# A change to a kernel

A Trainium2 kernel in raw Bass. Each change is traced through the code before it is run; then its result is given, and at the end why.

## The inputs

From the reference program:

~~~python
D_MODEL = 1024
BATCH = 1
SEQ = 256
DEPTH = 1
DEC_BATCH = 1
DEC_SEQ = 1024
PAST_LEN = 512
GRID_W = 64
HEAD_DIM = 64
ATTN_SCALE = HEAD_DIM ** -0.5
EPS = 1e-6
NA_HEADS = 8
NA_WIDTH = NA_HEADS * HEAD_DIM
NA_KH = 8
NA_KW = 16
NA_QCB = 16
NA_KCB = 32
NA_NCB = GRID_W // NA_QCB
WA_Q_HEADS = 8
WA_KV_HEADS = 2
WA_GROUP = WA_Q_HEADS // WA_KV_HEADS
WA_WIDTH = WA_Q_HEADS * HEAD_DIM
WA_KV_WIDTH = WA_KV_HEADS * HEAD_DIM
WINDOW = 128
WA_BLOCK = 128
ROPE_HALF = HEAD_DIM // 2
ROPE_BASE = 10000.0
IN_SPLITS = (NA_WIDTH, NA_WIDTH, NA_WIDTH, NA_WIDTH,
             WA_WIDTH, WA_KV_WIDTH, WA_KV_WIDTH, WA_WIDTH,
             D_MODEL, D_MODEL)
D_IN = 4 * NA_WIDTH + 2 * WA_WIDTH + 2 * WA_KV_WIDTH + 2 * D_MODEL
kernel_name = "hybrid_natten_swa_diffusion_step"
_drawn_inputs = setup_inputs
def setup_inputs(seed: int = 0) -> dict:
    key = jax.random.key(seed)
    ks = jax.random.split(key, 20)
    f32 = jnp.float32
    nrm = lambda k, shp, s: jax.random.normal(k, shp, f32) * s
    return {
        "x_prompt": nrm(ks[0], (BATCH, SEQ, D_MODEL), 1.0),
        "x_sample": nrm(ks[1], (DEC_BATCH, DEC_SEQ, D_MODEL), 1.0),
        "cache_a_k": nrm(ks[2], (DEC_BATCH, DEPTH, PAST_LEN, NA_HEADS, HEAD_DIM), 1.0),
        "cache_a_v": nrm(ks[3], (DEC_BATCH, DEPTH, PAST_LEN, NA_HEADS, HEAD_DIM), 1.0),
        "cache_b_k": nrm(ks[4], (DEC_BATCH, DEPTH, PAST_LEN, WA_KV_HEADS, HEAD_DIM), 1.0),
        "cache_b_v": nrm(ks[5], (DEC_BATCH, DEPTH, PAST_LEN, WA_KV_HEADS, HEAD_DIM), 1.0),
        "c": nrm(ks[6], (DEC_BATCH, D_MODEL), 1.0),
        "c_ctx": nrm(ks[7], (D_MODEL,), 1.0),
        "w_ada": nrm(ks[8], (DEPTH, D_MODEL, 3 * D_MODEL), D_MODEL ** -0.5),
        "b_ada": nrm(ks[9], (DEPTH, 3 * D_MODEL), 0.02),
        "w_in": nrm(ks[10], (DEPTH, D_MODEL, D_IN), D_MODEL ** -0.5),
        "rpb_a": nrm(ks[11], (DEPTH, NA_HEADS, 2 * NA_KH - 1, 2 * NA_KW - 1), 0.1),
        "sink_b": nrm(ks[12], (DEPTH, WA_Q_HEADS), 0.5),
        "w_br_a": nrm(ks[13], (DEPTH, NA_WIDTH, D_MODEL), NA_WIDTH ** -0.5),
        "w_br_b": nrm(ks[14], (DEPTH, WA_WIDTH, D_MODEL), WA_WIDTH ** -0.5),
        "w_out": nrm(ks[15], (DEPTH, D_MODEL, D_MODEL), D_MODEL ** -0.5),
        "final_norm_g": 1.0 + nrm(ks[16], (D_MODEL,), 0.02),
    }
def setup_inputs(seed=0):
    import zlib
    import numpy as np
    out = dict(_drawn_inputs(seed))
    spreads = {}
    factors = {'cache_a_k': 3.364,
     'cache_a_v': 3.015,
     'cache_b_k': 3.808,
     'cache_b_v': 3.406,
     'rpb_a': 64.0,
     'sink_b': 28.856,
     'final_norm_g': 8.197}
    for name, (base, spread) in spreads.items():
        noise = np.random.default_rng([zlib.crc32(name.encode()), seed]).standard_normal(out[name].shape)
        drawn = base * np.exp(spread * noise) if base else spread * noise
        out[name] = __import__('jax').numpy.asarray(drawn.astype(out[name].dtype))
    for name, factor in factors.items():
        out[name] = (out[name] * factor).astype(out[name].dtype)
    return out
~~~

## The kernel

This version passes the check below. Parts that the changes do not touch are left out, as marked.

~~~python
from contextlib import ExitStack
import numpy as np
import concourse.bass as bass
from concourse import mybir
F32 = mybir.dt.float32
# ... lines 6 to 11 stand in the diff
P = 128
D = 1024
KD = D // P
LAT, PROMPT = 1024, 256
TOK = LAT + PROMPT
# ... lines 17 to 29 left out
PAIRS = 4
EPS = 1e-6
QSCALE = -(HD ** -0.5)
KEY_SCALE = HD ** -0.5
BIG = 1e30
VH = 10
GROUPS = [(0, 512), (512, 512), (1024, 256)]
GATE_BLOCKS = 24
GPP = 3
# ... lines 39 to 41 left out
UNITS = [UNITS9] * (PAIRS - 1) + [UNITS10] * (PAIRS + 1)
UNIT0 = [sum(len(u) for u in UNITS[:p]) for p in range(2 * PAIRS + 1)]
ENDS = [[max(i for i, u in enumerate(units) if u[0] == b) + 1 for b in range(3)] for units in UNITS]
STEPS = 9
SAMPLES = STEPS - 1
NT = 7
SILU_BLOCKS = 8
def is_silu(p, u):
    return p * GPP + UNITS[p][u][0] < SILU_BLOCKS
def silus(units):
    every = [is_silu(p, u) for p in range(2 * PAIRS) for u in range(len(UNITS[p]))]
    return sum(every[:units])
# ... lines 54 to 59 stand in the diff
            mm = eng.matmul(out, lhs(a, k), rhs(b, k), start=(k == 0 and i == 0), stop=(k == n_k - 1 and i == 2))
    return mm
def front(nc, io, block, left, right, right_later, ident, scol, hm, hm_raw, wv, wkb, wt, wraw, craw, w_in, w_hi, w_lo, most):
    def sem(name):
        return nc.alloc_semaphore(name=name)
# ... lines 65 to 71 left out
    junk = left["junk"]
    spare = vout[:, :, :].rearrange("p a b -> p (a b)")
# ... lines 74 to 85 left out
    HW = VH * HD // 2
# ... lines 87 to 93 left out
    COLS = 2 * P
# ... lines 95 to 109 left out
    vmax, cst, ones = most["vmax"], most["cst"], most["ones"]
# ... lines 111 to 486 left out
    def _(dve):
# ... lines 488 to 616 left out
        for c in range(2):
            dve.tensor_tensor(grow[:, c * 512:(c + 1) * 512], t_ps[0:2, c, :], brow[c], ALU.add).then_inc(g_row, 1)
# ... lines 619 to 621 left out
def pairs(nc, io, block, hm, ident, wt, wraw, craw, w_in, w_hi, w_lo, tiles, own, counts, earlier_stage, branch, earlier_sums=None, f=None):
    A = branch == "a"
    def sem(name):
        return nc.alloc_semaphore(name=f"{name}_{branch}")
    q1, q2, kk, kc, ost, otmp = (tiles[n] for n in ("q1", "q2", "kk", "kc", "ost", "otmp"))
    pr = [tiles["pr"], tiles["pr2"]]
    gst = craw[:, :].rearrange("p (u c) -> p u c", u=2)
    mn, nm, mx, den, rden = (tiles[n] for n in ("mn", "nm", "mx", "den", "rden"))
# ... lines 630 to 635 stand in the diff
    VB = TOK // P
    vraw, v16, vc16 = (own[n] for n in ("vraw", "v16", "vc16"))
# ... lines 638 to 640 left out
    else:
        band, raw, swp, cos, sin = (own[n] for n in ("band", "raw", "swp", "cos", "sin"))
        rot = tiles["rot_b"]
    PROJ = 2 if A else 1
# ... lines 645 to 647 left out
    if A:
        SPLITS = [(3, 0, 1), (4, 0, 3), (2, 1, 5), (0, 1, 7), (1, 1, STEPS)]
        READY = [BEFORE - 1, BEFORE, BEFORE - 2, BEFORE + 1, BEFORE + 2]
    else:
        SPLITS = [(2, 0, 0), (3, 0, 2), (0, 1, 5), (1, 1, STEPS)]
# ... lines 653 to 674 left out
     pv_done, ot_done, o_done, d_done, g_done, proj_done, xa, xd, m1_done, den_done) = (counts[n] for n in COUNTS)
# ... lines 676 to 690 left out
    sink_in, kk_in = counts["sink_in"], [counts["kk_in0"], counts["kk_in1"]]
    base = 0 if A else PAIRS
    def split_at(n, p):
        at = SPLITS[n][2]
# ... lines 695 to 743 left out
    def weighted(pe, p, s):
# ... lines 745 to 748 left out
            pe.wait_ge(c_split, loads(p) * 3 + 3)
        for landed in xh_in + xl_in:
# ... lines 751 to 756 stand in the diff
        elif s == 0:
            work = [(v16[:, BLOCKS + kb], lambda part, kb=kb: turned_prompt(part, n, kb), 0, 4) for kb in range(2)]
        else:
            h = (s - 1) // 4 if A else 0
            work = [(vc16[:, kb * CH + h], lambda part, kb=kb: turned(part, n, kb, NT + kb), 0, 2) for kb in range(4)]
            for b, ts in shared(s):
                at = [t * NT + 4 + b - near0(s, t) for t in ts]
                work.append((v16[:, b * CH + h], lambda part, at=at: turned(part, n, at[0], at[-1]),
                             ts[0], len(ts)))
        for i, (v, probs, c0, nb) in enumerate(work):
            for part in range(2):
                mm = pe.matmul(o_ps[:, n % 2, c0 * P:(c0 + nb) * P], v.rearrange("p a c -> p (a c)"), probs(part),
# ... lines 769 to 774 stand in the diff
        act.wait_ge(pv_done, pb * STEPS + s + 1)
        act.wait_ge(o_done, pb * STEPS + s)
        cols = 4 * P if s == 0 else 2 * P
        bank = o_ps[:, (pb * STEPS + s) % 2, :]
        if A and s == 0:
            act.wait_ge(ko_out, (p + 1) * 16)
        act.activation(otmp[0:HD, 0:cols], bank[HD:P, 0:cols], ACT.Copy).then_inc(ot_done, 1)
    def add_halves(dve, p, s):
        pb = p + base
# ... lines 784 to 806 left out
    def _(sp):
        if A:
            sp.dma_start(sink[:, :], io["sink"].to_broadcast([P, 8])).then_inc(sink_in, 16)
# ... lines 810 to 813 left out
        def body(p, last):
            pb = p + base
            def load_tile(n):
                i, ahead, _ = SPLITS[n]
                q = p + ahead
                if last and ahead:
                    src = io["w_br"][n - 2]
                elif i >= PROJ:
                    src = io["w_gate"][(q + base) * GPP + (i - PROJ)]
                elif i == 1:
                    src = io["w_ka"][q]
                else:
# ... lines 826 to 831 stand in the diff
                sp.dma_start(craw[:, 0:PAST], io["ck" + branch][p]).then_inc(craw_in, 16)
                sp.dma_start(craw[:, PAST:PAST + 4 * CH * HD], io["cv" + branch][p]).then_inc(craw_in, 16)
            def load_bias(h):
                sp.wait_ge(m_done, pb * 2 * STEPS)
                sp.dma_start(comb[:, h, :], io["bias"][2 * p + h]).then_inc(comb_in[h], 16)
            def load_values():
# ... lines 838 to 848 left out
                sp.wait_ge(pv_done, PAIRS * STEPS)
# ... lines 850 to 872 left out
            def turn(s, part):
                n = pb * STEPS + s
                src, done, landed = ((ph, ph_done, xh_in), (pl, pl_done, xl_in))[part]
                for t in range(2):
# ... lines 877 to 879 left out
                    if n > 1:
                        sp.wait_ge(pv_done, n - 1)
                    k = blocks_of(s, t)
                    sp.dma_start_transpose(halves(part, n)[:, t, 0:k, :], src[:, t, 0:k * P]).then_inc(landed[t], 16)
            for s in range(STEPS):
# ... lines 885 to 894 left out
                    load_weight(sp, f, io, 4)
# ... lines 896 to 901 stand in the diff
                    load_keys(0, 1, LAT, TOK, kk_in[0])
# ... lines 903 to 916 left out
                if last and s == 6:
                    sp.wait_ge(d_done, UNIT0[pb] + 7)
# ... lines 919 to 1045 left out
    def _(act):
# ... lines 1047 to 1051 left out
        def body(p, last):
# ... lines 1053 to 1094 left out
            def exps(s):
                for t in range(2):
# ... lines 1097 to 1100 left out
                    if s == 0:
                        for h in range(2):
# ... lines 1103 to 1107 left out
                            if not A:
                                es = act.activation(esk[:, c:c + 1], nsk[:, h:h + 1], ACT.Exp, bias=mx[:, c:c + 1],
                                                    scale=-1.0)
# ... lines 1111 to 1113 left out
                    act.activation(probs_run(s, t, pb * STEPS + s), scores_run(s, t), ACT.Exp, bias=mx[:, t:t + 1], scale=-1.0,
                                   accum_out=den[:, t:t + 1]).then_inc(exp_done, 1)
# ... lines 1116 to 1118 left out
            def upper(s):
                n = pb * STEPS + s
                for t in range(2):
# ... lines 1122 to 1125 left out
                    if s == 0:
                        for h in range(2):
                            up_half = act.activation(prompt_part(ph, t, h), prompt_part(probs(pb * STEPS), t, h), ACT.Copy,
                                                     scale=rden[:, 2 * t + h:2 * t + h + 1])
# ... lines 1130 to 1133 left out
            def gate_out(u):
                b, t0, n = UNITS[pb][u]
                slot = GATE_SLOT[UNIT0[pb] + u]
                act.wait_ge(g_done, UNIT0[pb] + u + 1)
                act.dma_start(io["gates_d"][pb * GPP + b, :, t0:t0 + n], gst[:, slot, 0:n]).then_inc(g_out[slot], 16)
            def gate(u):
                n = UNITS[pb][u][2]
                before = UNIT0[pb] + u
                slot = GATE_SLOT[before]
                act.wait_ge(d_done, before + 1)
                if u < 2:
                    act.wait_ge(c_split, loads(p) * 3 + 2 + slot)
# ... lines 1146 to 1153 stand in the diff
                                  (d_done, UNIT0[pb] + ENDS[pb][1]), (d_done, UNIT0[pb] + ENDS[pb][2])][n]
                else:
# ... lines 1156 to 1167 stand in the diff
                if A and n == PROMPT_AT:
                    exps(0)
# ... lines 1170 to 1181 left out
            for s in range(STEPS):
# ... lines 1183 to 1185 left out
                    act.wait_ge(o_done, pb * STEPS + 3)
                    act.dma_start(io["o_d"][pb, :, 0:2 * P], ost[:, 0:2 * P]).then_inc(o_out, 16)
# ... lines 1188 to 1200 stand in the diff
                gate(STEPS)
                gate_out(STEPS)
# ... lines 1203 to 1219 left out
    def _(dve):
# ... lines 1221 to 1227 left out
        def body(p, last):
# ... lines 1229 to 1380 left out
            def lower(s, pair=(0, 1)):
                n = pb * STEPS + s
                for t in pair:
# ... lines 1384 to 1395 left out
                    cols = slice(0, blocks_of(s, t) * P)
                    dve.scalar_tensor_tensor(out=pl[:, t, cols], in0=probs_run(s, t, pb * STEPS + s), scalar=rden[:, t:t + 1],
                                             in1=ph[:, t, cols], op0=ALU.mult, op1=ALU.subtract).then_inc(pl_done, 1)
            def times_linear(u):
                n = UNITS[pb][u][2]
                before = UNIT0[pb] + u
                slot = gst[:, GATE_SLOT[before], 0:n]
# ... lines 1403 to 1411 stand in the diff
                                             ).then_inc(w_lo, 1)
                else:
                    dve.tensor_tensor(wt[:, SLOT[i], 1, :], wraw[:, :], wt[:, SLOT[i], 0, :].bitcast(F32), ALU.subtract
                                      ).then_inc(w_lo, 1)
            def tile_lows(s):
# ... lines 1417 to 1422 stand in the diff
                if n == CACHE_AT and fresh(p) and not (A and p > 0):
# ... lines 1424 to 1441 left out
            for s in range(STEPS):
# ... lines 1443 to 1459 left out
                elif s > 0:
# ... lines 1461 to 1466 stand in the diff
                lower(STEPS - 1)
# ... lines 1468 to 1472 left out
            if A and is_silu(pb, STEPS - 1):
# ... lines 1474 to 1479 left out
        turns(dve, body)
# ... lines 1481 to 1486 stand in the diff
WT = 2 * KD
def weight(f, m, part):
    w = f["wb"][m][:, part, :] if m < KD else f["wo"][m - KD][:, part, :]
    return w.rearrange("p (k c) -> p k c", c=256) if m < 4 else w
def weight_raw(f, m):
    if m < 4:
        return f["unused"][:, 4 * (m - 2):4 * (m - 1), 0:256]
    return f["stage"][(m - 2) % 4]
def wait_split(eng, f, m):
    if m >= 2:
        eng.wait_ge(f["w_lo"], m - 1)
def tile_high_f(act, f, m):
# ... lines 1499 to 1509 stand in the diff
        src = src.rearrange("p (k c) -> p k c", c=256)
    sp.dma_start(weight_raw(f, m), src).then_inc(f["w_in"][(m - 2) % 4], 16)
def load_first_gate(sp, f, io, n):
    sp.dma_start(f["oz0"][:, n, 0, :, :], io["gates_d"][2 * n:2 * n + 2, :, 0:CT].rearrange("b p t -> p b t")
                 ).then_inc(f["first_in"][n], 16)
def load_first_sums(sp, f, io, n):
    sp.dma_start(f["oz0"][:, n, 1, :, :], io["o_d"][2 * n:2 * n + 2, :, 0:CT].rearrange("b p t -> p b t")
                 ).then_inc(f["first_in"][n], 16)
def load_gt(sp, f, io, i, j):
    src = io["gates_d"][8:24, :, bass.ds(i * CT, CT)].rearrange("(w j) p t -> j p w t", w=2)[j]
    if isinstance(i, int) and i == 0 and j >= EARLY_GATES:
        done = f["gt_in"][j % GSLOTS] if j < LATE_GATES else f["first_in"][j % GSLOTS]
        sp.dma_start(f["gt_first"][:, j - EARLY_GATES, :, :], src).then_inc(done, 16)
        return
    sp.dma_start(f["gt"][(j + 2) % GSLOTS][:, :, :], src).then_inc(f["gt_in"][j % GSLOTS], 16)
# ... lines 1525 to 1538 stand in the diff
        return nc.alloc_semaphore(name=f"{name}_f")
    f = dict(own)
    f["w_in"] = [sem(f"w_in{s}") for s in range(4)]
    f["first_in"] = [sem(f"first_in{n}") for n in range(PIECES)]
    f["gt_in"] = [sem(f"gt_in{s}") for s in range(GSLOTS)]
    for n in ("w_hi", "w_lo", "og_prod", "og_hi", "og_lo"):
        f[n] = sem(n)
    return f
def finish(nc, io, block, f, counts, w_lo, o_out_a, ko_out, o_out, x_used, sums):
    def sem(name):
        return nc.alloc_semaphore(name=f"{name}_f")
    og, oz, oz0, gt, tp, mg, x, y, gate, gain = (
        f[n] for n in ("og", "oz", "oz0", "gt", "tp", "mg", "x", "y", "gate", "gain"))
    ss, rms, rstd, epsc = (f[n] for n in ("ss", "rms", "rstd", "epsc"))
    b_ps, y_ps, wb, wo = f["b_ps"], f["y_ps"], f["wb"], f["wo"]
    w_in = f["w_in"]
    og_prod, og_hi, og_lo = f["og_prod"], f["og_hi"], f["og_lo"]
    s_done, m_done, exp_done, c_split, o_done, g_done, pv_done = (
        counts[n] for n in ("s_done", "m_done", "exp_done", "c_split", "o_done", "g_done", "pv_done"))
# ... lines 1558 to 1560 left out
    b_prod, summed, mg_hi, mg_lo = (sem(n) for n in ("b_prod", "summed", "mg_hi", "mg_lo"))
# ... lines 1562 to 1564 left out
    y_mm, gated, res, sq_done, rms_done, r_done, y_done = (
# ... lines 1566 to 1576 left out
    tail_ps = [y_ps[:, 1, 0:512], y_ps[:, 1, 512:768], y_ps[:, 0, 0:256]]
# ... lines 1578 to 1659 left out
    def _(act):
        def root(i, e):
            act.wait_ge(res, i * 4 + 2 * e + 2)
            act.activation(x[:, e, :], y[:, e, :], ACT.Square, accum_out=ss[:, e:e + 1]).then_inc(sq_done, 1)
# ... lines 1664 to 1666 left out
        act.wait_ge(d_done, UNIT0[ALL])
# ... lines 1668 to 1676 left out
        def body(i, first, last):
# ... lines 1678 to 1680 left out
            for j in range(KD):
                if first:
# ... lines 1683 to 1689 stand in the diff
            if first:
                for m in LAST_WEIGHTS:
# ... lines 1692 to 1694 left out
            if last:
# ... lines 1696 to 1704 left out
                act.activation(rms[:, 1:2], tail_ss[2], ACT.Sqrt, bias=tail_sum, scale=1.0 / D).then_inc(rms_done, 1)
                act.wait_ge(t_gain, 3)
                act.wait_ge(r_done, i * 2 + 2)
                act.activation(y[:, 1, 512:], x[:, 1, 512:], ACT.Copy, scale=rstd[:, 1:2]).then_inc(t_out, 1)
                act.wait_ge(t_out, 1)
                act.dma_start(io["y"][i * CT + P:i * CT + 2 * P, 512:], y[:, 1, 512:]).then_inc(y_out[1], 16)
        turns(act, body)
    @block.gpsimd
# ... lines 1713 to 1719 stand in the diff
            first_low(pool, f, n)
        def body(i, first, last):
            for j in range(KD):
# ... lines 1723 to 1731 stand in the diff
        turns(pool, body)
    @block.tensor
    def _(pe):
        pe.wait_ge(exp_done, ALL * 2 * STEPS)
        def body(i, first, last):
            def branch(j, br):
                if first and br == 0:
                    if j < 2:
                        pe.wait_ge(w_lo, TILES_TOTAL - 1 + j)
                    wait_split(pe, f, j)
                if j == 0:
                    pe.wait_ge(og_lo, i * PIECES + 2 * br + 2)
                if not (first and j < 2):
                    pe.wait_ge(b_prod, 2 * (i * KD + j - 2) + br + 1)
                split_mm(pe, b_ps[:, j % 2, br, 0:CT],
                         lambda a, k: wb[j][:, a, (4 * br + k) * P:(4 * br + k + 1) * P],
                         lambda b, k: og[:, 2 * br + k // 2, b, k % 2, :], 4).then_inc(b_done[br], 1)
# ... lines 1749 to 1766 left out
            def output(e, n, k, cols=None, out=None):
                cols = cols or slice(n * 512, (n + 1) * 512)
                for q, (a, b) in enumerate(((0, 0), (0, 1), (1, 0))):
                    mm = pe.matmul(out or y_ps[:, e, cols], mg[a][:, k, e * P:(e + 1) * P], wo[k][:, b, cols],
# ... lines 1771 to 1773 left out
            if first:
# ... lines 1775 to 1780 left out
                for e in range(2):
                    for k in range(BOTH_TILES, KD):
                        if e == 0:
                            pe.wait_ge(mg_lo, i * KD + k + 1)
# ... lines 1785 to 1788 left out
            for e in range(2):
                for n in range(2):
                    pe.wait_ge(gated, i * 4 + 2 * e + n - 3)
                    if last and e == 1 and n == 1:
                        pe.wait_ge(gated, i * 4 + 1)
# ... lines 1794 to 1797 left out
                    for k in range(KD):
                        if e == 0 and n == 0:
                            pe.wait_ge(mg_lo, i * KD + k + 1)
                        output(e, n, k)
        turns(pe, body)
    @block.vector
# ... lines 1804 to 1810 stand in the diff
                dve.wait_ge(b_done[1], i * KD)
            dve.tensor_copy(og[:, n, 0, :, :], oz[:, n % 2, 0, :, :]).then_inc(og_hi, 1)
        def scaled(i, e):
            dve.wait_ge(rms_done, i * 2 + e + 1)
            dve.reciprocal(rstd[:, e:e + 1], rms[:, e:e + 1]).then_inc(r_done, 1)
            dve.wait_ge(r_done, i * 2 + e + 1)
            dve.scalar_tensor_tensor(out=y[:, e, :], in0=y[:, e, :], scalar=rstd[:, e:e + 1], in1=gain[:, :],
                                     op0=ALU.mult, op1=ALU.mult).then_inc(y_done, 1)
# ... lines 1819 to 1825 stand in the diff
                dve.tensor_tensor(x[:, 1, cols], y[:, 1, cols], gain[:, cols], ALU.mult).then_inc(t_gain, 1)
                if q == 1:
                    dve.wait_ge(sq_done, i * 2 + 3)
                    dve.tensor_tensor(tail_sum, tail_ss[0], tail_ss[1], ALU.add).then_inc(t_sum, 1)
                    dve.wait_ge(t_sum, 1)
                    dve.tensor_scalar(tail_sum, tail_sum, 1.0 / D, None, ALU.mult).then_inc(t_sum, 1)
                    dve.wait_ge(t_sum, 2)
                    dve.tensor_scalar(tail_sum, tail_sum, EPS, None, ALU.add).then_inc(t_sum, 1)
            dve.wait_ge(rms_done, i * 2 + 2)
            dve.reciprocal(rstd[:, 1:2], rms[:, 1:2]).then_inc(r_done, 1)
# ... lines 1836 to 1841 stand in the diff
                g = f["gt_first"][:, j - EARLY_GATES, :, :]
            else:
# ... lines 1844 to 1848 left out
            if not (first and j < 2):
                dve.wait_ge(mg_lo, i * KD + j - 1)
            for br in range(2):
                dve.wait_ge(b_done[br], i * KD + j + 1)
                dve.scalar_tensor_tensor(out=tp[j % 2][:, br, :], in0=g[:, br, :], scalar=1.0, in1=b_ps[:, j % 2, br, 0:CT],
                                         op0=ALU.add, op1=ALU.mult).then_inc(b_prod, 1)
# ... lines 1855 to 1858 left out
        add_halves(dve, PAIRS - 1, STEPS - 2)
# ... lines 1860 to 1875 stand in the diff
                    if OZ_BEFORE <= m < OZ_BEFORE + 2:
                        gate_o(i + 1, m - OZ_BEFORE)
            if not last:
                for n in range(2 if first else 0, PIECES):
# ... lines 1880 to 1883 left out
            for e in range(2):
# ... lines 1885 to 1889 left out
                    continue
# ... lines 1891 to 1897 stand in the diff
                    scaled(i, e)
        turns(dve, body)
COUNTS = ("craw_in", "c_split", "ckh", "cvh", "s_done", "m_done", "exp_done", "r_done", "ph_done", "pl_done",
          "v1_done", "v_split", "scale", "pv_done", "ot_done", "o_done", "d_done", "g_done", "proj_done", "xa", "xd",
# ... lines 1902 to 1904 left out
CACHED, BOTTOM = 2560, 3840
def build(nc, io):
    w_in, w_hi, w_lo = (nc.alloc_semaphore(name=n) for n in ("w_in", "w_hi", "w_lo"))
    def sb(stack, name, shape, dt=F32, side="left"):
        return stack.enter_context(nc.sbuf_tensor(name, shape, dt, side=side))
    def ps(stack, name, shape):
        return stack.enter_context(nc.psum_tensor(name, shape, F32))
# ... lines 1912 to 1923 stand in the diff
        ident = sb(ctx, "ident_sb", [P, P])
        with ExitStack() as first:
# ... lines 1926 to 1929 left out
            small["junk"] = sb(first, "junk", [P, D], mybir.dt.bfloat16, "right")
# ... lines 1931 to 1936 left out
            wt = sb(ctx, "wt", [P, 3, 2, D], F32R)
            wraw = sb(ctx, "wraw", [P, D])
            craw = sb(ctx, "craw", [P, D])
# ... lines 1940 to 1948 left out
        tiles = {n: sb(ctx, n, shape, dt) for n, shape, dt in (
# ... lines 1950 to 1954 left out
            ("pr", [P, 2, NT * P], F32), ("rot_b", [P, 512], F32), ("spare_p", [P, 256], F32), ("xh", [P, 2, 2, NT, P], F16), ("xl", [P, 2, 2, NT, P], F16))}
        tiles.update(turn, **most)
        psum = ExitStack()
        for n, shape in (("s_ps", [P, 4, 512]), ("o_ps", [P, 2, 512]), ("d_ps", [P, 2, 512])):
            tiles[n] = ps(psum, f"{n}_pairs", shape)
        psum.close()
        with ExitStack() as region:
# ... lines 1962 to 1967 stand in the diff
                ("vc16", [P, 4, 2, HD], F16), ("band", [P, NB], F32), ("pad", [P, 128], F32), ("gap", [P, 2048], F32), ("raw", [P, 512], F32), ("swp", [P, 512], F32),
# ... lines 1969 to 2006 stand in the diff
                              w_in, w_hi, w_lo, most)
        o_out_a, ko_out, sums_a = pairs(nc, io, block, hm, ident, wt, wraw, craw, w_in, w_hi, w_lo, tiles, own_a, counts,
                                (stored, taken), "a")
        o_out, x_used, sums_b = pairs(nc, io, block, hm, ident, wt, wraw, craw, w_in, w_hi, w_lo, tiles, own_b, counts,
                              (o_out_a, ko_out), "b", sums_a, f)
        finish(nc, io, block, f, counts, w_lo, o_out_a, ko_out, o_out, x_used, sums_b)
def constants():
# ... lines 2014 to 2016 left out
    half = HD // 2
# ... lines 2018 to 2025 left out
def neighbourhood():
    r, q = np.arange(P)[:, None] // CW, np.arange(P)[:, None] % CW
    kr, kc = np.arange(P)[None] // CW, np.arange(P)[None] % CW
    first = np.clip(r - NA_KH // 2, 0, ROWS - NA_KH)
    in_rows = (kr >= first) & (kr < first + NA_KH)
    at, inside = [], []
# ... lines 2032 to 2054 left out
    cols = f(w_in)[0].reshape(KD, P, -1).transpose(1, 0, 2)
    v = np.concatenate([cols[:, :, 1024:1536], cols[:, :, 2688:2816]], -1)
    half = VH * HD // 2
# ... lines 2058 to 2068 left out
    at, inside = neighbourhood()
# ... lines 2070 to 2082 left out
    io = {}
# ... lines 2084 to 2086 left out
        io[name] = nc.dram_tensor(name, shape, F32, kind="Internal").ap()
    for name, shape in OUTS.items():
        io[name] = nc.dram_tensor(name, shape, F32, kind="ExternalOutput").ap()
# ... lines 2090 to 2096 left out
~~~

## The check

Each version is built for the chip and then run in the instruction-level simulator with its race detector on. The run must end, and the outputs must be finite and agree with the reference within bounds. A version can fail by a data race, a semaphore race, a deadlock, NaN or inf, wrong values, a read of memory that it has not written, or a refusal by the build. The simulator fills memory that was never written with NaN and refuses most reads of bytes that still belong to an earlier tile.

## Change 1, to the kernel above

~~~diff
--- before.py
+++ after.py
@@ -6,6 +6,10 @@
 F32R = mybir.dt.float32r
 F16 = mybir.dt.float16
 UP = 32768.0
+HALF_UP = 16384.0
+SUM_DOWN = 2.0 ** -24
+SQUARE_DOWN = 2.0 ** -16
+LEAST = 1e-13
 ALU = mybir.AluOpType
 ACT = mybir.ActivationFunctionType
 AX = mybir.AxisListType
@@ -54,6 +58,9 @@
 GATE_SLOT = [(UNIT0[p] + u) % 2 if p < PAIRS else u % 2 for p in range(2 * PAIRS) for u in range(len(UNITS[p]))]
 def in_slot(slot, units):
     return GATE_SLOT[:units].count(slot)
+SQUARED = [e for p in range(PAIRS) for s in range(STEPS)
+           for e in ([("w", p * SAMPLES + s - 2)] if s >= 1 and p * SAMPLES + s >= 2 else [])
+           + ([("g", silus(UNIT0[p] + s))] if is_silu(p, s) else [])] + [("w", PAIRS * SAMPLES - 1)]
 def split_mm(eng, out, lhs, rhs, n_k, first=0, last=None):
     for k in range(first, n_k if last is None else last):
         for i, (a, b) in enumerate(((0, 0), (0, 1), (1, 0))):
@@ -630,6 +637,12 @@
     sink, nsink, nsk, esk, den2 = (tiles[n] for n in ("sink", "nsink", "nsk", "esk", "den2"))
     s_ps, o_ps, d_ps = (tiles[n] for n in ("s_ps", "o_ps", "d_ps"))
     g_ps = o_ps[:, 1, :]
+    f_ps = o_ps[:, 1, 2 * P:4 * P]
+    pre, mx3, half_raw = tiles["pre"], tiles["mx3"], tiles["half"]
+    PRE, SCALED, FACTORS = 32, 7, 12
+    MAXIMA_AT, SPREAD_AT = 1, 3
+    pre_in, sq_sum = counts["pre_in"], counts["sq_sum"]
+    junk = tiles["rot_b"]
     vmax, ones, gm, g1, vs, gs, sc = (tiles[n] for n in ("vmax", "ones", "gm", "g1", "vs", "gs", "sc"))
     ph, pl, xh, xl = (tiles[n] for n in ("ph", "pl", "xh", "xl"))
     CH = 2 if A else 1
@@ -751,6 +764,10 @@
             pe.wait_ge(landed, (n + 1) * 16)
         if n > 1:
             pe.wait_ge(o_done, n - 1)
+        if not A and p == 0 and s == MAXIMA_AT + 2:
+            pe.wait_ge(scale, SCALED + 4)
+        if not A and p == 0 and s == SPREAD_AT + 2:
+            pe.wait_ge(scale, SCALED + 7)
         if s == 0 and A:
             work = [(v16[:, (BLOCKS + kb) * CH + h], lambda part, b=2 * h + kb: turned(part, n, b, NT + b), 2 * h, 2)
                     for h in range(2) for kb in range(2)]
@@ -769,6 +786,12 @@
                                start=(part == 0 and (i == 0 or (s == 0 and c0 > 0 and i == 2))),
                                stop=(part == 1 and (i == len(work) - 1 or (s == 0 and i % 2 == 1))),
                                skip_group_check=True)
+        if not A and p == 0 and s == MAXIMA_AT:
+            pe.wait_ge(scale, SCALED + 3)
+            mm = pe.transpose(f_ps[0:3, 0:P], mx3[:, 0:3], ident[:, :])
+        if not A and p == 0 and s == SPREAD_AT:
+            pe.wait_ge(scale, SCALED + 5)
+            mm = pe.matmul(f_ps[:, 0:3], ones[0:3, :], mx3[0:3, 4:7], start=True, stop=True)
         mm.then_inc(pv_done, 1)
     def low_half(act, p, s):
         pb = p + base
@@ -826,6 +849,12 @@
                     src = io["w_q"][q + base]
                 sp.wait_ge(w_lo, p * TILES + BEFORE + n)
                 sp.dma_start(wraw[:, :], src).then_inc(w_in, 16)
+            def load_half(hh):
+                m, h = hh // 2, hh % 2
+                src = io["w_br"][m] if m < KD else io["w_out"][:, m - KD, :]
+                if hh > 0:
+                    sp.wait_ge(sq_sum, SQUARED.index(("w", hh - 1)) + 1)
+                sp.dma_start(half_raw[:, :], src[:, h * 512:(h + 1) * 512]).then_inc(pre_in, 16)
             def load_caches():
                 for slot in range(2):
                     sp.wait_ge(g_out[slot], in_slot(slot, UNIT0[pb]) * 16)
@@ -896,6 +925,8 @@
                 if last and s == 7:
                     load_weight(sp, f, io, 3)
                 turn(s, 1)
+                if A and s >= 1:
+                    load_half(p * SAMPLES + s - 1)
                 if A and p == PAIRS - 1 and s == 5:
                     load_keys(0, 0, 0, TOK, kk_in[0])
                 if A and p == PAIRS - 1 and s == 6:
@@ -1146,8 +1177,25 @@
                 act.wait_ge(g_out[slot], in_slot(slot, before) * 16)
                 act.activation(gst[:, slot, 0:n], d_ps[:, before % 2, 0:n], ACT.Tanh, scale=0.5
                                ).then_inc(tanh_done if is_silu(pb, u) else g_done, 1)
+            def weights_square(hh):
+                at = SQUARED.index(("w", hh))
+                if at:
+                    act.wait_ge(sq_sum, at)
+                act.wait_ge(pre_in, (hh + 1) * 16)
+                act.activation(junk[:, 0:512], half_raw[:, :], ACT.Square, scale=SQUARE_DOWN, accum_out=pre[:, hh:hh + 1]
+                               ).then_inc(sq_sum, 1)
+            def silu_square(u):
+                n = UNITS[pb][u][2]
+                before = UNIT0[pb] + u
+                at = silus(before)
+                order = SQUARED.index(("g", at))
+                if order:
+                    act.wait_ge(sq_sum, order)
+                act.wait_ge(g_done, before + 1)
+                act.activation(junk[:, 0:n], gst[:, GATE_SLOT[before], 0:n], ACT.Square, scale=SQUARE_DOWN,
+                               accum_out=vmax[:, at:at + 1]).then_inc(sq_sum, 1)
             def tile_high(n):
-                i = SPLITS[n][0] if not (last and n == 3) else 2
+                i = SPLITS[n][0]
                 act.wait_ge(w_in, (p * TILES + BEFORE + n + 1) * 16)
                 if A:
                     sem, value = [(proj_done, p * NG + 3), (proj_done, p * NG + 6), (d_done, UNIT0[pb] + ENDS[pb][0]),
@@ -1156,12 +1204,18 @@
                     sem, value = [(d_done, UNIT0[pb]), (d_done, UNIT0[pb] + ENDS[pb][0]), (proj_done, proj0 + p * NG + 3),
                                   (d_done, UNIT0[pb] + ENDS[pb][1 if last else 2])][n]
                 act.wait_ge(sem, value)
+                if last and n >= 2:
+                    act.wait_ge(scale, SCALED + FACTORS)
+                    act.activation(f["wb"][n - 2][:, 0, :], wraw[:, :], ACT.Copy, scale=f["fac"][:, OF_BRANCH]).then_inc(w_hi, 1)
+                    return
                 act.activation(wt[:, SLOT[i], 0, :], wraw[:, :], ACT.Copy, scale=KEY_SCALE if A and i == 1 else 1.0
                                ).then_inc(w_hi, 1)
             def tile_highs(s):
                 for n in range(len(SPLITS)):
                     if split_at(n, p) == s:
                         tile_high(n)
+            if not A and p == 0:
+                weights_square(PRE - 1)
             for n in range(NG):
                 if n == CACHE_AT and fresh(p) and not (A and p > 0):
                     split_keys()
@@ -1188,13 +1242,20 @@
                 if s > 0:
                     exps(s)
                 upper(s)
+                if not A and p == 0 and s == 0:
+                    act.wait_ge(scale, SCALED + 2)
+                    act.activation(mx3[:, 0:3], mx3[:, 0:3], ACT.Sqrt).then_inc(scale, 1)
                 if s == 0 and UNITS_AHEAD:
                     gate(0)
                     gate_out(0)
                 gate(s + UNITS_AHEAD)
                 if A:
                     tile_highs(s)
+                    if s >= 1 and p * SAMPLES + s >= 2:
+                        weights_square(p * SAMPLES + s - 2)
                 gate_out(s + UNITS_AHEAD)
+                if A and is_silu(pb, s):
+                    silu_square(s)
                 if not A:
                     tile_highs(s)
             if A and not ahead:
@@ -1403,9 +1464,36 @@
                 dve.wait_ge(tanh_done, silus(before + 1))
                 dve.scalar_tensor_tensor(out=slot, in0=slot, scalar=1.0, in1=d_ps[:, before % 2, 0:n],
                                          op0=ALU.add, op1=ALU.mult).then_inc(g_done, 1)
+            def all_maxima():
+                dve.wait_ge(sq_sum, len(SQUARED))
+                dve.tensor_reduce(mx3[:, 0:2], pre[:, :].rearrange("p (w h) -> p w h", w=2), AX.X, ALU.add).then_inc(scale, 1)
+                dve.tensor_reduce(mx3[:, 2:3], vmax[:, 0:silus(UNIT0[PAIRS])], AX.X, ALU.add).then_inc(scale, 1)
+            def maxima_over_partitions():
+                dve.wait_ge(pv_done, pb * STEPS + MAXIMA_AT + 1)
+                dve.tensor_reduce(mx3[0:3, 3:4], f_ps[0:3, 0:P], AX.X, ALU.max).then_inc(scale, 1)
+                dve.wait_ge(scale, SCALED + 4)
+                dve.tensor_scalar(mx3[0:3, 4:7], ident[0:3, 0:3], mx3[0:3, 3:4], None, ALU.mult).then_inc(scale, 1)
+            def all_factors():
+                fac, mul3 = f["fac"], tiles["mul3"]
+                dve.wait_ge(pv_done, pb * STEPS + SPREAD_AT + 1)
+                dve.tensor_scalar(mul3[:, 0:2], f_ps[:, 0:2], LEAST * SQUARE_DOWN, 1.0 / HALF_UP / SQUARE_DOWN, ALU.max, ALU.mult).then_inc(scale, 1)
+                dve.tensor_scalar(mul3[:, 2:3], f_ps[:, 2:3], LEAST * SQUARE_DOWN, UP * UP / HALF_UP / SQUARE_DOWN, ALU.max, ALU.mult).then_inc(scale, 1)
+                dve.wait_ge(scale, SCALED + 7)
+                dve.reciprocal(fac[:, 0:3], mul3[:, 0:3]).then_inc(scale, 1)
+                dve.tensor_tensor(mul3[:, 3:4], mul3[:, 0:1], mul3[:, 1:2], ALU.mult).then_inc(scale, 1)
+                dve.wait_ge(scale, SCALED + 9)
+                dve.tensor_tensor(mul3[:, 4:5], mul3[:, 3:4], mul3[:, 2:3], ALU.mult).then_inc(scale, 1)
+                dve.wait_ge(scale, SCALED + 10)
+                dve.scalar_tensor_tensor(out=fac[:, OF_RESULT], in0=mul3[:, 4:5], scalar=1.0 / SUM_DOWN, in1=sc[:, :],
+                                         op0=ALU.mult, op1=ALU.mult).then_inc(scale, 1)
+                dve.memset(fac[:, OF_MERGED], SUM_DOWN).then_inc(scale, 1)
             def tile_low(n):
-                i = SPLITS[n][0] if not (last and n == 3) else 2
+                i = SPLITS[n][0]
                 dve.wait_ge(w_hi, p * TILES + BEFORE + n + 1)
+                if last and n >= 2:
+                    dve.scalar_tensor_tensor(out=f["wb"][n - 2][:, 1, :], in0=wraw[:, :], scalar=f["fac"][:, OF_BRANCH],
+                                             in1=f["wb"][n - 2][:, 0, :], op0=ALU.mult, op1=ALU.subtract).then_inc(w_lo, 1)
+                    return
                 if A and i == 1:
                     dve.scalar_tensor_tensor(out=wt[:, SLOT[i], 1, :], in0=wraw[:, :], scalar=KEY_SCALE,
                                              in1=wt[:, SLOT[i], 0, :].bitcast(F32), op0=ALU.mult, op1=ALU.subtract
@@ -1417,6 +1505,8 @@
                 for n in range(len(SPLITS)):
                     if split_at(n, p) == s:
                         tile_low(n)
+            if not A and p == 0:
+                all_maxima()
             for n in range(NG):
                 if A and p == 0 and n == 0:
                     most_of_all()
@@ -1461,6 +1551,10 @@
                     tile_lows(s - 1)
                     if s >= 3:
                         add_halves(dve, p, s - 3)
+                    if p == 0 and s - 3 == MAXIMA_AT:
+                        maxima_over_partitions()
+                    if p == 0 and s - 3 == SPREAD_AT:
+                        all_factors()
                 if last and s in GATED_AT:
                     first_gated(dve, f, GATED_AT.index(s))
             if BEHIND:
@@ -1481,6 +1575,7 @@
     return o_out, (ko_out if A else x_used), (weighted, low_half, add_halves, ost)
 CT = 256
 PIECES = 4
+OF_BRANCH, OF_OUT, OF_SUMS, OF_RESULT, OF_MERGED = (slice(i, i + 1) for i in range(5))
 GSLOTS = 4
 EARLY_GATES, LATE_GATES = 2, 6
 CHUNKS_ = TOK // CT
@@ -1499,11 +1594,12 @@
     act.wait_ge(f["w_in"][(m - 2) % 4], ((m - 2) // 4 + 1) * 16)
     if m == KD - 1:
         act.wait_ge(f["w_lo"], 2)
-    act.activation(weight(f, m, 0), weight_raw(f, m), ACT.Copy).then_inc(f["w_hi"], 1)
+    act.activation(weight(f, m, 0), weight_raw(f, m), ACT.Copy, scale=f["fac"][:, OF_BRANCH if m < KD else OF_OUT]
+                   ).then_inc(f["w_hi"], 1)
 def tile_low_f(dve, f, m):
     dve.wait_ge(f["w_hi"], m - 1)
-    dve.tensor_tensor(weight(f, m, 1), weight_raw(f, m), weight(f, m, 0).bitcast(F32), ALU.subtract
-                      ).then_inc(f["w_lo"], 1)
+    dve.scalar_tensor_tensor(out=weight(f, m, 1), in0=weight_raw(f, m), scalar=f["fac"][:, OF_BRANCH if m < KD else OF_OUT],
+                             in1=weight(f, m, 0), op0=ALU.mult, op1=ALU.subtract).then_inc(f["w_lo"], 1)
 def load_weight(sp, f, io, m):
     src = io["w_br"][m] if m < KD else io["w_out"][:, m - KD, :]
     if m < 4:
@@ -1525,14 +1621,14 @@
 def first_gated(dve, f, n):
     oz0, og = f["oz0"], f["og"]
     dve.wait_ge(f["first_in"][n], 32)
-    dve.scalar_tensor_tensor(out=oz0[:, n, 1, :, :], in0=oz0[:, n, 1, :, :], scalar=f["sc"][:, 0:1],
+    dve.scalar_tensor_tensor(out=oz0[:, n, 1, :, :], in0=oz0[:, n, 1, :, :], scalar=f["fac"][:, OF_SUMS],
                              in1=oz0[:, n, 0, :, :], op0=ALU.mult, op1=ALU.mult).then_inc(f["og_prod"], 1)
     dve.wait_ge(f["og_prod"], n + 1)
     dve.tensor_copy(og[:, n, 0, :, :], oz0[:, n, 1, :, :]).then_inc(f["og_hi"], 1)
 def first_low(pool, f, n):
     oz0, og = f["oz0"], f["og"]
     pool.wait_ge(f["og_hi"], n + 1)
-    pool.tensor_tensor(og[:, n, 1, :, :], oz0[:, n, 1, :, :], og[:, n, 0, :, :].bitcast(F32), ALU.subtract
+    pool.tensor_tensor(og[:, n, 1, :, :], oz0[:, n, 1, :, :], og[:, n, 0, :, :], ALU.subtract
                        ).then_inc(f["og_lo"], 1)
 def finish_tables(nc, own):
     def sem(name):
@@ -1683,7 +1779,7 @@
                     for m in EXTRA[j]:
                         tile_high_f(act, f, m)
                 act.wait_ge(summed, i * KD + j + 1)
-                act.activation(mg[0][:, j, :], tp[j % 2][:, 0, :], ACT.Copy).then_inc(mg_hi, 1)
+                act.activation(mg[0][:, j, :], tp[j % 2][:, 0, :], ACT.Copy, scale=f["fac"][:, OF_MERGED]).then_inc(mg_hi, 1)
                 if first and j == 0:
                     act.wait_ge(o_done, ALL * STEPS)
                     act.dma_start(io["o_d"][ALL - 1, :, LAT - P:TOK], ost[:, LAT - P:TOK]).then_inc(o_out, 16)
@@ -1713,7 +1809,7 @@
     def _(pool):
         def og_low(i, n):
             pool.wait_ge(og_hi, i * PIECES + n + 1)
-            pool.tensor_tensor(og[:, n, 1, :, :], oz[:, n % 2, 0, :, :], og[:, n, 0, :, :].bitcast(F32), ALU.subtract
+            pool.tensor_tensor(og[:, n, 1, :, :], oz[:, n % 2, 0, :, :], og[:, n, 0, :, :], ALU.subtract
                                ).then_inc(og_lo, 1)
         pool.memset(epsc[:, 0:1], EPS).then_inc(eps_set, 1)
         for n in range(PIECES):
@@ -1723,9 +1819,6 @@
                 pool.wait_ge(b_prod, (i * KD + j) * 2 + 2)
                 pool.tensor_tensor(tp[j % 2][:, 0, :], tp[j % 2][:, 0, :], tp[j % 2][:, 1, :], ALU.add
                                    ).then_inc(summed, 1)
-                pool.wait_ge(mg_hi, i * KD + j + 1)
-                pool.tensor_tensor(mg[1][:, j, :], tp[j % 2][:, 0, :], mg[0][:, j, :].bitcast(F32), ALU.subtract
-                                   ).then_inc(mg_lo, 1)
             if not last:
                 for n in range(PIECES):
                     og_low(i + 1, n)
@@ -1804,7 +1897,7 @@
     def _(dve):
         def gate_o(i, n):
             dve.wait_ge(oz_in[n % 2], ((i - 1) * (PIECES // 2) + n // 2 + 2) * 32)
-            dve.scalar_tensor_tensor(out=oz[:, n % 2, 0, :, :], in0=oz[:, n % 2, 0, :, :], scalar=f["sc"][:, 0:1],
+            dve.scalar_tensor_tensor(out=oz[:, n % 2, 0, :, :], in0=oz[:, n % 2, 0, :, :], scalar=f["fac"][:, OF_SUMS],
                                      in1=oz[:, n % 2, 1, :, :], op0=ALU.mult, op1=ALU.mult).then_inc(og_prod, 1)
             dve.wait_ge(og_prod, i * PIECES + n + 1)
             if n == 0:
@@ -1819,7 +1912,8 @@
         def tail(i):
             for q, cols in enumerate(TAIL):
                 dve.wait_ge(y_mm, i * 4 + 2 + q + 1)
-                dve.tensor_tensor(y[:, 1, cols], tail_ps[q], gate[:, cols], ALU.mult).then_inc(gated, 1)
+                dve.scalar_tensor_tensor(out=y[:, 1, cols], in0=tail_ps[q], scalar=f["fac"][:, OF_RESULT], in1=gate[:, cols],
+                                         op0=ALU.mult, op1=ALU.mult).then_inc(gated, 1)
                 dve.wait_ge(gated, i * 4 + 2 + q + 1)
                 dve.tensor_tensor(y[:, 1, cols], y[:, 1, cols], x[:, 1, cols], ALU.add).then_inc(res, 1)
                 dve.wait_ge(res, i * 4 + 2 + q + 1)
@@ -1836,6 +1930,10 @@
             dve.wait_ge(r_done, i * 2 + 2)
             dve.wait_ge(t_gain, 3)
             dve.tensor_scalar(y[:, 1, 0:512], x[:, 1, 0:512], rstd[:, 1:2], None, ALU.mult).then_inc(y_done, 1)
+        def merged_low(i, j):
+            dve.wait_ge(mg_hi, i * KD + j + 1)
+            dve.scalar_tensor_tensor(out=mg[1][:, j, :], in0=tp[j % 2][:, 0, :], scalar=f["fac"][:, OF_MERGED],
+                                     in1=mg[0][:, j, :], op0=ALU.mult, op1=ALU.subtract).then_inc(mg_lo, 1)
         def products(i, first, j):
             late = j % GSLOTS >= LATE_GATES - GSLOTS
             if first and j >= EARLY_GATES:
@@ -1860,16 +1958,20 @@
         products(0, True, 1)
         tile_low_f(dve, f, 4)
         add_halves(dve, PAIRS - 1, STEPS - 1)
+        merged_low(0, 0)
         def body(i, first, last):
             for j in range(KD):
                 if not (first and j < 2):
                     products(i, first, j)
+                if j > 0 and not (first and j == 1):
+                    merged_low(i, j - 1)
                 if j == 1 and not first:
                     for e in range(2):
                         scaled(i - 1, e)
                 if first:
                     for m in EXTRA[j]:
                         tile_low_f(dve, f, m)
+            merged_low(i, KD - 1)
             if first:
                 for m in LAST_WEIGHTS:
                     tile_low_f(dve, f, m)
@@ -1891,7 +1993,8 @@
                 for n in range(2):
                     half = slice(n * 512, (n + 1) * 512)
                     dve.wait_ge(y_mm, i * 4 + 2 * e + n + 1)
-                    dve.tensor_tensor(y[:, e, half], y_ps[:, e, half], gate[:, half], ALU.mult).then_inc(gated, 1)
+                    dve.scalar_tensor_tensor(out=y[:, e, half], in0=y_ps[:, e, half], scalar=f["fac"][:, OF_RESULT],
+                                             in1=gate[:, half], op0=ALU.mult, op1=ALU.mult).then_inc(gated, 1)
                     dve.wait_ge(gated, i * 4 + 2 * e + n + 1)
                     dve.tensor_tensor(y[:, e, half], y[:, e, half], x[:, e, half], ALU.add).then_inc(res, 1)
                 if last:
@@ -1912,12 +2015,12 @@
     with ExitStack() as ctx:
         most = {n: sb(ctx, n, shape) for n, shape in (
             ("vmax", [P, 24]), ("ones", [P, P]), ("gm", [P, 1]), ("g1", [P, 1]), ("vs", [P, 1]), ("gs", [P, 1]),
-            ("sc", [P, 1]))}
+            ("sc", [P, 1]), ("pre", [P, 32]), ("mx3", [P, 8]), ("fac", [P, 8]), ("mul3", [P, 8]))}
         with ExitStack() as cached:
             most["cst"] = sb(cached, "cst", [P, CACHED])
         turn = {n: sb(ctx, n, shape, dt) for n, shape, dt in (
             ("ph", [P, 2, NT * P], F16), ("pl", [P, 2, NT * P], F16), ("pr2", [P, 2, NT * P], F32))}
-        sb(ctx, "spare", [P, BOTTOM - 4 * NT * P - 24 - P - 5 * 8])
+        sb(ctx, "spare", [P, BOTTOM - 4 * NT * P - 24 - P - 5 * 8 - 32 - 3 * 8])
         with ExitStack() as early:
             hm_raw = sb(early, "h_raw", [P, 2, KD, TOK])
         hm = sb(ctx, "h", [P, 2, KD, TOK], F32R)
@@ -1962,6 +2065,7 @@
             own_a = {n: sb(region, n + "_a", shape, dt) for n, shape, dt in (
                 ("vraw", [P, BLOCKS + 2, 2 * HD], F32), ("v16", [P, 2 * BLOCKS + 4, 2, HD], F16),
                 ("vc16", [P, 8, 2, HD], F16), ("gap", [P, 512], F32), ("comb", [P, 2, NB + 2 * EDGE], F32))}
+        tiles["half"] = own_a["gap"]
         with ExitStack() as region:
             own_b = {n: sb(region, n + "_b", shape, dt) for n, shape, dt in (
                 ("vraw", [P, BLOCKS + 2, HD], F32), ("v16", [P, BLOCKS + 2, 2, HD], F16),
@@ -1969,38 +2073,40 @@
                 ("cos", [P, LAT], F32), ("sin", [P, LAT], F32))}
     with ExitStack() as ctx:
         sb(ctx, "turned", [P, BOTTOM])
-        wb = [wt[:, 0, :, :], wt[:, 1, :, :]] + [sb(ctx, f"wb{j}", [P, 2, D], F32R) for j in range(2, KD - 1)]
+        wb = [sb(ctx, f"wb{j}", [P, 4, D], F16) for j in range(2, KD - 1)]
         with ExitStack() as early:
             unused = sb(early, "unused", [P, KD, TOK])
-        wb.append(sb(ctx, f"wb{KD - 1}", [P, 2, D], F32R))
-        wo = [sb(ctx, f"wo{k}", [P, 2, D], F32R) for k in range(4)]
-        sb(ctx, "kept", [P, P + 4 * D])
-        wo.append(sb(ctx, "wo4", [P, 2, D], F32R))
+        wb.append(sb(ctx, f"wb{KD - 1}", [P, 4, D], F16))
+        wo = [sb(ctx, f"wo{k}", [P, 4, D], F16) for k in range(4)]
+        sb(ctx, "kept", [P, P])
+        wb = [sb(ctx, f"wb{j}", [P, 4, D], F16) for j in range(2)] + wb
+        wo.append(sb(ctx, "wo4", [P, 4, D], F16))
         own_f = {"y": sb(ctx, "y_f", [P, 2, D])}
-        wo.append(sb(ctx, "wo5", [P, 2, D], F32R))
+        wo.append(sb(ctx, "wo5", [P, 4, D], F16))
         with ExitStack() as early:
             sb(early, "kept_q", [P, 1024])
             own_f["gt_first"] = sb(early, "gt_first", [P, KD - EARLY_GATES, 2, CT])
-        wo += [sb(ctx, f"wo{k}", [P, 2, D], F32R) for k in range(6, KD)]
+        wo += [sb(ctx, f"wo{k}", [P, 4, D], F16) for k in range(6, KD)]
         own_f.update({n: sb(ctx, n + "_f", shape) for n, shape in (
             ("x", [P, 2, D]), ("gate", [P, D]), ("gain", [P, D]), ("kept", [P, GAP2]))})
         own_f["mg"], own_f["tp"] = [], []
         for n in range(2):
-            own_f["mg"].append(sb(ctx, f"mg{n}", [P, KD, CT], F32R))
+            own_f["mg"].append(sb(ctx, f"mg{n}", [P, KD, CT], F16))
+            sb(ctx, f"kept_mg{n}", [P, KD * CT // 2])
             own_f["tp"].append(sb(ctx, f"tp{n}", [P, 2, CT]))
         own_f["oz"] = sb(ctx, "oz", [P, 2, 2, 2, CT])
         gt = [sb(ctx, f"gt{n}", [P, 2, CT]) for n in range(GSLOTS)]
         own_f["gt"] = [gt[1], gt[0], gt[2], gt[3]]
         with ExitStack() as early:
             own_f["oz0"] = sb(early, "oz0", [P, PIECES, 2, 2, CT])
-        own_f["og"] = sb(ctx, "og", [P, PIECES, 2, 2, CT], F32R)
+        own_f["og"] = sb(ctx, "og", [P, PIECES, 4, 2, CT], F16)[:, :, 0:2, :, :]
         own_f["b_ps"] = ps(ctx, "b_ps", [P, 2, 2, 512])
         own_f["y_ps"] = ps(ctx, "y_ps", [P, 2, D])
         x = own_f["x"]
         own_f.update(wb=wb, wo=wo, stage=[wraw[:, :], craw[:, :], x[:, 0, :], x[:, 1, :]], unused=unused)
-        own_f["sc"] = most["sc"]
+        own_f["fac"] = most["fac"]
     own_f.update({n: tiles["norm_f"][:, 2 * i:2 * i + 2] for i, n in enumerate(("ss", "rms", "rstd", "epsc"))})
-    counts = {n: nc.alloc_semaphore(name=n + "_pairs") for n in COUNTS + ("g_out0", "g_out1", "sink_in", "kk_in0", "kk_in1", "xh_in0", "xh_in1", "xl_in0", "xl_in1")}
+    counts = {n: nc.alloc_semaphore(name=n + "_pairs") for n in COUNTS + ("g_out0", "g_out1", "sink_in", "kk_in0", "kk_in1", "xh_in0", "xh_in1", "xl_in0", "xl_in1", "pre_in", "sq_sum")}
     f = finish_tables(nc, own_f)
     with nc.Block() as block:
         stored, taken = front(nc, io, block, left, right, later, ident, small["scol"], hm, hm_raw, wv, wkb, wt, wraw, craw,
~~~

### Trace

1. Hunks in order.
- Constants: HALF_UP, SUM_DOWN, SQUARE_DOWN, LEAST, and the list SQUARED.
- `pairs` names: `f_ps` (bank 1 of `o_ps`, columns 256:512), `pre`, `mx3`, `half`, `junk` = `rot_b`.
- PE: four `scale` waits in `weighted`, a transpose and a ones matmul into `f_ps`.
- SP: `load_half` into `half`, `pre_in`.
- ACT: `weights_square`, `silu_square`, scaled `tile_high`, a Sqrt on `mx3`.
- DVE: `all_maxima`, `maxima_over_partitions`, `all_factors`, scaled `tile_low`.
- Finish: fp16 `wb`, `wo`, `mg`, `og`; `fac` scales; `merged_low` moves from pool to DVE.
- Build: new small tiles, a smaller spare, `tiles["half"] = own_a["gap"]`, tensors of their own for `wb[0]` and `wb[1]`.

2. Does SQUARED match ACT's program order? At p=0, s=0 there is only ("g",0). s=1 has no "w", since 0*8+1 < 2. s=2 gives ("w",0), and s=8 gives ("w",6). p=1, s=1 gives 7; p=3, s=8 gives 30; branch b then adds 31. ACT calls `weights_square` before `silu_square` in each step, the same order. `load_half(p*8+s-1)` covers 0 to 31, and `pre` has 32 columns.

3. Silu columns: blocks 0 to 7. Pairs 0 and 1 have nine units each, all silu; pair 2 gives blocks 6 and 7. With three units a block the sum is 24, and `vmax` has 24 columns. The old contents of `vmax` are consumed by `most_of_all` on DVE before the first `times_linear`. `silu_square` waits `g_done`, which that later DVE work raises.

4. Can `load_half` jam SP? `load_half(1)` at s=2 waits for w0, which ACT runs in its own s=2 and which needs `pre_in` 16 from SP s=1. `load_half(31)` waits for w30 at ACT p=3, s=8. ACT step s needs turns of earlier steps only, as far as printed. The place of `load_tile` within the SP step is left out. No cycle appears in the printed lines.

5. The count of `scale` from 7. `all_maxima` gives 9. The Sqrt waits 9 and gives 10. The transpose waits 10. The max gives 11; DVE waits 11 and the diagonal gives 12. The ones matmul waits 12. The two `tensor_scalar` give 13 and 14, and the wait is SCALED+7 = 14. Reciprocal gives 15 and a product 16, waited as 16. The next gives 17, waited as 17. Then 18, and the memset gives 19 = SCALED+12. All agree.

6. PSUM bank 1. Branch b has pb=4, so s=1 is n=37, bank 1, columns 0:256 for the sums; `f_ps` has columns 256:512. The transpose comes after the group and carries `pv_done`, so `low_half` cannot read early. DVE reads `f_ps` at s=4, after `add_halves(1)`. PE's next use of bank 1 is n=39 at s=3, held by `pe.wait_ge(scale, SCALED + 4)`. It already needs `o_done` 38 from the same DVE step, so no cycle forms. s=3 and s=5 repeat this with 14. The transpose clearing the bank's bits harms nothing, since the group there is finished and the next one starts afresh.

7. Is `junk` safe where b uses `rot_b`? ACT's last junk write is w31. DVE's `all_maxima` at the start of b waits `len(SQUARED)`, which covers it. The lines writing `rot` are left out.

8. `half` is `own_a["gap"]`, bytes 12288 to 14336 of the region (5120 + 5120 + 2048 before it). Region b has 6144 bytes before `band`, then pad 512 and gap 8192. The bytes lie in b's gap if NB is at most 1408. NB is left out; the gap ends at 14848+4*NB, past 14336.

9. `gst` is a view of `craw`. `silu_square(8)` of pair 0 reads slot 0, `craw[:, 0:512]`, after `gate_out(8)`. `load_caches` of pair 1 waits only `g_out`, and the finish of that DMA says nothing about the ACT read. SP's last `load_half(7)` waits for w6, which precedes ("g",8). Can the cache DMA then overwrite the read? Another chain may exist: `load_tile(0)` of pair 1 waits `w_lo` for pair 0's tile 4, which SPLITS lists at STEPS; if it is split there, that is after `silu_square(8)` in ACT's queue, and ScalarE's queue is strict FIFO. If so, and if SP issues that load before `load_caches`, the read is ordered. The call order is left out, as is `split_at`'s body, so this remains a risk and not a finding.

10. Scaling. `fac` 0 and 1 are 2^14/norm. `fac` 2 is 1/(norm_g * 2^16), and raw sums up to about 2^30 times a gate give at most 2^14, within fp16. The merged sum is at most roughly 2^36 times 2^-24 times a small factor, also in range. OF_RESULT is m0*m1*m2*sc/SUM_DOWN, the exact inverse. A typical merged value near 0.003 has a low half with step 6e-8, an error of about 1e-5 of the value.

11. `og` over `oz0`. The n stride is 4*2*256*2 = 4096 bytes, as in `oz0`. Parts 0 and 1 fill bytes 0 to 2048, the gate half already consumed (`og_prod` wait). The product at 2048 to 4096 stays intact for `first_low`.

12. Build places. `wb` tiles are 4*D fp16 = 8192 bytes, the old size. `kept` loses 4*D floats, and `wb0` and `wb1` fill exactly that, the first two slots of `wt` if `wt` follows `ident`. `mg` is 4096 plus kept 4096. The new small tiles take 32+24 floats, subtracted from spare.

13. `merged_low`. `products(0,2)` waits `mg_lo` 1, given by `merged_low(0,0)` before the body; j=2 then does 1, j=3 does 2, and 7 follows the loop. For i=1, `products(1,1)` waits 8, already given. `merged_low(0,0)` waits `mg_hi` 1; ACT first does EXTRA[0], whose stage slots are free up to m=8, since m=4 is already split. EXTRA is left out. `mg[1]` is rewritten only after `mg_hi`, as on pool.

14. Does DVE read `fac` ordered? `tile_high` waits SCALED+FACTORS on ACT, then `w_hi` releases DVE's `tile_low`, which covers all five columns for what DVE reads from there on. `last` must be false in branch a, since its `load_tile` would otherwise fetch `w_br`, so `f=None` is not touched.

15. Operand rules. fp16 with fp16 feeds the matmuls; pool touches SBUF only; each DVE `scalar_tensor_tensor` has at most one PSUM tensor.

16. Weighing. No certain fault stands. The riskiest access is the `silu_square` read of `craw` against the next cache load, closed only if pair 0's tile 4 is split after that read and the `w_lo` wait of `load_tile` precedes that load. The `f_ps` use is closed by `pe.wait_ge(scale, SCALED + 4)`. The forecast is a pass, with a data race as the main alternative.

Verdict before the run: it passes the check (chance of passing: 62 in 100).

### Result

The version failed with a data race.

~~~text
RaceCondition: Single-core race (core 0)
WRITE(craw) without proper synchronization with prior op READ(craw) which is Activation instruction #192, but this WRITE is only synchronized with Activation instructions through #190. The current op is SDMA packets on HWDGE queue of SP (qSPDynamicHW) engines 0,1,2,3,4,5,6,7,8,9,10,11,12,13,14,15 (#140 on engine 0).
Prior Instruction I-5278 : ACT Activation wait:S[g_done_pairs]>=9 out=[dt.float32@rot_b_set:[[512, 128], [1, 426]], dt.float32@vmax_set+8:[[24, 128], [1, 1]]] in=[dt.float32@craw_set:[[1024, 128], [1, 426]], 0, 0.0000152587890625, 0] func=ActivationFunctionType.Square  update:S[sq_sum_pairs]++1
Current Instruction I-1848 :  SP DMACopy wait:S[g_out1_pairs]>=64 out=[dt.float32@craw_set:[[1024, 128], [1, 512]]] in=[dt.float32@in_cka_set+65536:[[512, 128], [1, 512]]] queue=qSPDynamicHW mode=Copy oob_is_err=True cce_op=AluOpType.bypass single_packet=False ant_dge_precooked=True  update:S[craw_in_pairs]+=16
~~~

## Trying a fix

Step 9 found this. `READ(craw)` #192, with `g_done_pairs` >= 9 and `vmax_set+8`, is `silu_square(8)` of pair 0. The current DMA, with `g_out1_pairs` >= 64, is pair 1's key load. `load_caches` needs its own `sq_sum` wait for the last earlier silu square.

~~~diff
--- before.py
+++ after.py
@@ -859,4 +859,6 @@
                 for slot in range(2):
                     sp.wait_ge(g_out[slot], in_slot(slot, UNIT0[pb]) * 16)
+                if pb > 0:
+                    sp.wait_ge(sq_sum, SQUARED.index(("g", silus(UNIT0[pb]) - 1)) + 1)
                 sp.dma_start(craw[:, 0:PAST], io["ck" + branch][p]).then_inc(craw_in, 16)
                 sp.dma_start(craw[:, PAST:PAST + 4 * CH * HD], io["cv" + branch][p]).then_inc(craw_in, 16)
~~~

For pair 1 the wait is `sq_sum` >= 16, which includes ("g", 8), and every later square waits for the earlier counts. It also guards the value load and later pairs. The squares needed rest on halves loaded in earlier pairs, so a deadlock is unlikely. The larger risk is a fault that the early stop hid: branch b, the new places or the fp16 finish never came to the check. A pass is somewhat likelier than not. Chance of passing: 66 in 100.

The patched version failed with a data race.

~~~text
RaceCondition: Single-core race (core 0)
WRITE(rot_b) without proper synchronization with prior op WRITE(rot_b) which is Activation instruction #499, but this WRITE is only synchronized with Activation instructions through #496.
Prior Instruction I-10242 : ACT Activation wait:S[pre_in_pairs]>=512 out=[dt.float32@rot_b_set:[[512, 128], [1, 512]], dt.float32@pre_set+31:[[32, 128], [1, 1]]] in=[dt.float32@gap_a_set:[[512, 128], [1, 512]], 0, 0.0000152587890625, 0] func=ActivationFunctionType.Square  update:S[sq_sum_pairs]++1
Current Instruction I-10245 : ACT Activation wait:S[x_used_b]>=0 out=[dt.float32@rot_b_set:[[512, 128], [1, 256]]] in=[dt.float32@s_ps_pairs_set:[[2048, 128], [1, 256]], 0, -0.125, 0] func=ActivationFunctionType.Copy  update:S[r_raw_b]++1
~~~

### A second try, on top of the first

The run shows the first try's cause was right: the `craw` race is gone, and a fault that it hid now shows. Prior instruction #499 is `weights_square(31)` at the start of branch b: `pre_in_pairs` >= 512 is (31 + 1) * 16, its output is `junk`, which is `rot_b`, columns 0:512, and `pre_set+31`. The current instruction, a Copy from `s_ps` into columns 0:256 of `rot_b`, waits only `x_used_b` >= 0 and raises `r_raw_b`. Both run on ACT, whose queue order does not count as completion: the Copy is synchronized only through #496. The change moved the squares' junk output there. DVE's `all_maxima` waits for `len(SQUARED)` on `sq_sum`, ACT does not. SQUARED has 32 + 24 = 56 entries and that square is the last, so ACT has to wait for `len(SQUARED)` right after it, ahead of every projection of branch b.

~~~diff
--- before.py
+++ after.py
@@ -1219,4 +1219,5 @@
             if not A and p == 0:
                 weights_square(PRE - 1)
+                act.wait_ge(sq_sum, len(SQUARED))
             for n in range(NG):
                 if n == CACHE_AT and fresh(p) and not (A and p > 0):
~~~

The wait orders the Copy after all squares, which already form one chain on `sq_sum`. No deadlock is added: the count of 56 is reached by the square just issued, and its input needs only loads from branch a. The counts of `scale` and of the other semaphores stay. The remaining risk is a later fault in branch b or in the fp16 finish, neither of which has run to its end yet. A pass is somewhat likelier than not. Chance of passing: 64 in 100.

The patched version passed the check.

The run confirms that both waits together pass; it was not made on a chip. The patch cures both reported races. The `craw` wait gives up only that the cache load, and what SP issues behind it, could start before the last silu square of the pairs before it; in branch b it repeats ("g", 23), which the load of pair 3 has already waited for. The second try says that the change moved the squares' junk output to `rot_b`; these squares and that output are new with the change. No run tested the ACT wait without the SP wait. No other place to mend shows in the printed code.

## Why change 1 failed

The rule that decides the first fault: a DMA may overwrite bytes only after every reader of them has finished, and a store's semaphore covers that store and what was ordered before it, not a reader issued behind it. It comes from the message; the Trainium skill's DMA page likewise gives completion semaphores as the ordering. Before the change the store of `gate_out` was the last reader of a slot, so `g_out` was enough.

That order is missing on a chip too. Whether it bites is unclear: by the Trainium skill's ScalarE and DMA pages the Square takes about 0.54 µs and a DMA's fixed cost is about 2 µs.

The second fault has its own rule, again from the message: for the race detector, a later ScalarE write to the same bytes as an earlier ScalarE write needs a wait or an explicit drain that shows the earlier write complete. A wait for that count on another engine, here DVE, does not supply it unless this engine in turn waits for something that the other raises afterwards. No run here shows whether a chip would let two such ACT writes land out of order.

The trace in hindsight. Step 9 found the exact pair of accesses and then let it go, supposing that `load_tile(0)` of pair 1, with its `w_lo` wait, might be issued first. Step 16 rested the pass on that unseen order, and the first message shows that no such order covered the load.

The printed code offered a better test. The change adds a reader of `gst` after the store, yet leaves both `g_out` waits of `load_caches` as they were. Of the `sq_sum` waits on SP, the nearest stops at ("w", 6), one entry short of ("g", 8), as step 9 also noted.

Step 7 went too far in calling `junk` covered: the wait in `all_maxima` is on DVE alone and does not hold back ACT. The second run shows that ACT itself writes `rot_b` next. The check that would have caught it is to ask, for each engine that writes the buffer in branch b, which wait that engine has; the patched version adds the missing one.

The recounts of `SQUARED`, of `scale` from 9 to 19, of the 24 silu columns and of the `gap` bytes hold.

To carry over. When a change adds a reader of a buffer behind the DMA store that used to be its last reader, check that every later overwrite is ordered, by a wait or a chain of waits, after the new reader's completion; the store's semaphore does not cover it. When it adds a writer to a shared buffer, check each engine that writes there next, the writer's own included.
